# A change to a kernel

A Trainium2 kernel in Tile. Each change is traced through the code before it is run; then its result is given, and at the end why.

## The inputs

From the reference program:

~~~python
D_MODEL = 1024
BATCH = 1
SEQ = 256
DEPTH = 2
CHUNK = 64
Q_BLOCK = 128
ROPE_BASE = 10000.0
LN_EPS = 1e-5
NEG = -1e30
RET_HEADS = 4
RET_DIM = 64
RET_W = RET_HEADS * RET_DIM
MLA_HEADS = 8
MLA_NOPE = 64
MLA_ROPE = 32
MLA_V = 64
MLA_Q_RANK = 256
MLA_KV_RANK = 128
MLA_W = MLA_HEADS * MLA_V
MLSTM_HEADS = 4
MLSTM_DIM = 64
MLSTM_W = MLSTM_HEADS * MLSTM_DIM
MLSTM_CONV = 4
MIX_W = RET_W + MLA_W + MLSTM_W
IN_SIZES = (RET_W, RET_W, RET_W, RET_W, MLA_Q_RANK, MLA_KV_RANK, MLA_ROPE, MLSTM_W, MLSTM_W, MLSTM_W, MLSTM_W, MLSTM_HEADS, MLSTM_HEADS)
IN_IS_VALUE = (False, False, True, False, False, False, False, False, False, True, False, False, False)
D_IN = sum(IN_SIZES)
D_FF = 2816
N_EXPERTS = 8
TOP_K = 2
D_FF_EXPERT = 3584
N_DENSE = (DEPTH + 1) // 2
N_MOE = DEPTH // 2
DN_ALPHA = (2 * DEPTH) ** 0.25
DN_BETA = (8 * DEPTH) ** -0.25
kernel_name = 'hybrid_retention_mla_mlstm_moe_block'
~~~

The reference program's inputs, by name, type and shape:

~~~text
x: float32 [1, 256, 1024]
w_in: float32 [2, 1024, 2472]
ret_gn_w: float32 [2, 256]
mla_q_norm_w: float32 [2, 256]
mla_w_uq: float32 [2, 256, 768]
mla_kv_norm_w: float32 [2, 128]
mla_w_ukv: float32 [2, 128, 1024]
mlstm_conv_w: float32 [2, 4, 512]
mlstm_conv_b: float32 [2, 512]
mlstm_b_i: float32 [2, 4]
mlstm_b_f: float32 [2, 4]
mlstm_gn_w: float32 [2, 256]
w_out: float32 [2, 1024, 1024]
ln1_w: float32 [2, 1024]
ln1_b: float32 [2, 1024]
ffn_w_gate: float32 [1, 1024, 2816]
ffn_w_up: float32 [1, 1024, 2816]
ffn_w_down: float32 [1, 2816, 1024]
moe_router: float32 [1, 1024, 8]
moe_w_gate: float32 [1, 8, 1024, 3584]
moe_w_up: float32 [1, 8, 1024, 3584]
moe_w_down: float32 [1, 8, 3584, 1024]
ln2_w: float32 [2, 1024]
ln2_b: float32 [2, 1024]
~~~

## The kernel

This version passes the check below. Parts that the changes do not touch are left out, as marked.

~~~python
import math
from contextlib import ExitStack
import numpy as np
import concourse.bass as bass
import concourse.tile as tile
from concourse import mybir
from concourse.bass import ds
from concourse._compat import with_exitstack
F32 = mybir.dt.float32
F32R = mybir.dt.float32r
BF16 = mybir.dt.bfloat16
I32 = mybir.dt.int32
AF = mybir.ActivationFunctionType
OP = mybir.AluOpType
AX = mybir.AxisListType
P = 128
S = 256
D = 1024
KT = D // P
# ... lines 20 to 31 left out
MHL, MHM = 6, 4
# ... lines 33 to 38 left out
BEHF = 1
FINE = 8
BEHR = 0
KEEP = {2, 4, 6, 7, 8, 10, 11, 12, 13, 14, 19, 25, 26, 27, 29, 31, 33, 36, 38, 40, 44, 46, 54, 56, 59, 61, 63, 64, 67, 69, 74, 75, 78, 84, 85, 86, 87, 88, 90, 97, 101, 103, 106, 108, 110, 112, 113, 115, 116, 117, 119, 122, 123, 124, 125, 129, 131, 132, 135, 137, 139, 142, 144, 146, 147, 149, 150, 152, 157, 159, 162, 165, 169, 171, 173, 175, 177, 178, 179, 182, 183, 185, 187}
BEHL = ((0, 0), (0, 1), (1, 0))
WR = (20, 55, 90)
XPOOL = ((0, 0), (0, 1), (1, 1))
RSH = (0, 1)
RXS = (1,)
CF = 0
WF = 0
WM = 5
WARM_NS = 60
W0 = 25
W00 = 60
LT = 1
LX = 11
W1 = 0
FDN = 7
WHERE = [None] * 4 + ["e1r"] * 5 + ["wp"] * (MHL - MHM) + ["eb"] * NEB
ONCE = ["xg0", "xg1", "xp"]
XG = ["xg%d" % i for i in (0, 2, 0, 2, 1, 3, 1, 3)]
CAP = 128
HALF = CAP // 2
GAPS = 32, 160, 160
SGM, HTB, OHB = 2, 1, 1
NS = D_FE // 512
ORDER = [(0, 4), (1, 5), (2, 6), (3, 7)]
UNITS = [(e, s) for pair in ORDER for s in range(NS) for e in pair]
LATS = [{
        "ln": 25450, "conv": 10850, "lf": 4300, "scan": 1800, "soft": 5750, "copy": 1150, "dw": 3950, "cw": 150,
        "norm": 7150, "cell": 14450, "center": 7150, "turned": 400, "top": 3550, "latent": 6600, "gif": 400,
        "latent_free": 10500, "turn_free": 1000, "c": 650, "ur_free": 1700, "pcl_free": 0, "u": 50,
        "conv_free": 5800, "mqk": 8650, "v_free": 1050, "v": 1700, "up_free": 0, "qk": 2950, "vm_free": 100,
        "vm": 250, "pt_free": 1250, "att_free": 4750, "att": 0, "cell_free": 650, "rot_free": 850, "rqk": 3700,
        "rv_free": 0, "rv": 1200, "ret_free": 14450, "ln_skip": 300, "p_latent": 0, "p_conv": 11, "p_rot": 9,
        "p_out": 9, "p_proj": 12, "p_gates": 2, "p_up": 2, "p_att": 10, "p_cell": 2, "p_cell_out": 8, "p_ret": 2,
        "p_ret_out": 9},
    {
        "ln": 106150, "conv": 2250, "lf": 3800, "scan": 12000, "soft": 4500, "copy": 1750, "dw": 2650, "cw": 5500,
        "norm": 7300, "cell": 22500, "center": 3150, "turned": 1450, "top": 2300, "latent": 5950, "gif": 650,
        "latent_free": 10400, "turn_free": 500, "c": 1450, "ur_free": 450, "pcl_free": 0, "u": 0,
        "conv_free": 6950, "mqk": 300, "v_free": 450, "v": 1400, "up_free": 2750, "qk": 2600, "vm_free": 1100,
        "vm": 1600, "pt_free": 1000, "att_free": 3250, "att": 500, "cell_free": 1150, "rot_free": 300, "rqk": 4700,
        "rv_free": 0, "rv": 1200, "ret_free": 140450, "ln_skip": 2000, "p_latent": 5, "p_conv": 3, "p_rot": 6,
        "p_out": 2, "p_proj": 12, "p_gates": 5, "p_up": 7, "p_att": 1, "p_cell": 9, "p_cell_out": 4, "p_ret": 2,
        "p_ret_out": 0}]
def host_constants():
# ... lines 87 to 104 left out
    for h in range(RH):
        g = math.log(1.0 - 2.0 ** (-5.0 - h))
        d = np.where(diff >= 0, np.exp(np.maximum(diff, 0) * g) * 0.125, 0.0).astype(f32)
        dec.append(d)
# ... lines 109 to 125 left out
    for k in KEPT + EARLY + [k for k in c if k not in KEPT + EARLY + LATE] + LATE:
        off[k] = (o, c[k].shape[1])
        o += c[k].shape[1]
        cols.append(c[k].astype(f32))
# ... lines 130 to 143 left out
        self.time = None
    def fire(self, drv, dt):
        self.time = drv.t + dt
class Driver:
# ... lines 148 to 158 left out
    def add(self, prio, gen):
        self.n += 1
        self.chains.append([prio, self.n, gen, W(), self.t])
    def free(self, dt):
        self.released.append(self.t + dt)
    def ready(self, c):
        w = c[3]
        r = c[4] + w.dt
        for e in w.ev:
            if e.time is None:
# ... lines 169 to 177 left out
    def run(self):
        while self.chains:
            when = [(self.ready(c), c) for c in self.chains]
            now = [c for r, c in when if r <= self.t]
            if not now:
                self.t = min(r for r, _ in when)
# ... lines 184 to 189 left out
            try:
                c[3] = next(c[2])
# ... lines 192 to 194 left out
class Feed:
    def __init__(self):
        self.pieces, self.there, self.places, self.ahead = [], [], {}, AHEAD
        self.halves, self.done, self.behind, self.conv, self.free = [], 0, [], CONV, 0
    def add(self, *pieces, place=None):
        self.pieces += [(f, place) for f in pieces]
    def load(self, n):
        while n > 0 and self.pieces:
            f, place = self.pieces[0]
            if place is not None and place not in self.places:
                return
            self.pieces.pop(0)
            piece = Piece(self, f(*([self.places[place]] if place else [])))
            self.there.append(piece)
            n -= 1
    def next(self):
        self.load(self.ahead + 1 - len(self.there))
        return self.there.pop(0)
    def split(self, n):
        while self.done < min(n, len(self.halves)):
# ... lines 215 to 219 left out
class Piece:
    def __init__(self, feed, make):
        self.feed, self.make, self.out, self.n = feed, make, [None, None], len(feed.halves)
        feed.halves += [(self, 0), (self, 1)]
    def __getitem__(self, i):
        self.feed.split(self.n + i + 1 + self.feed.conv)
        return self.out[i]
@with_exitstack
def tile_hybrid_block(
    ctx: ExitStack, tc: tile.TileContext,
    x, x_t, w_in, mla_w_uq, mla_w_ukv, small, vecs, w_out, ln1_w, ln1_b, ffn_wg, ffn_wu, ffn_wd,
    router, moe_wg, moe_wu, moe_wd, ln2_w, ln2_b, cst, out, stop=None, dbg=None,
):
    nc = tc.nc
    pe, act, dve, pool, sp = nc.tensor, nc.scalar, nc.vector, nc.gpsimd, nc.sync
    def enter(*a, **k):
        return ctx.enter_context(tc.tile_pool(*a, **k))
    def gap(pl, n, tag):
        pl.tile([P, n // 4], F32, tag=tag, bufs=1, name=tag)
    ring = enter(name="ring", bufs=NRING)
    whl = enter(name="whl", bufs=MHL)
    bigp = enter(name="bigp", bufs=4)
# ... lines 242 to 245 left out
    def big(shape, dtype=F32R):
        return bigp.tile([P] + shape, dtype, tag="big", name="big")
# ... lines 248 to 257 left out
    def piece(src, a, b, by_col=False, pair=None, raw=None, cut=None, fine=False):
# ... lines 259 to 268 left out
        elif cut is None:
            sp.dma_start(wv, src)
        else:
            sp.dma_start(wv[:, :a // 2], src[:, :a // 2])
            cut.append(lambda: sp.dma_start(wv[:, a // 2:], src[:, a // 2:]))
        def half(i):
# ... lines 275 to 281 left out
            with ExitStack() as st:
                for i_ in feed.behind if feed.done > feed.free else ():
                    st.enter_context(tc.issue_after(i_))
                if feed.done - 1 in KEEP:
                    st.enter_context(tc.issue_after(next(j for j in reversed(nc.cur_bb.bb.instructions) if j.engine == dve.engine)))
                for c in ([(slice(None), j) for j in range(a_)] if a_ > 1 else [(slice(None), slice(None), slice(j * 512, j * 512 + 512)) for j in range(2)]) if fine else [slice(None)]:
                    act.copy(hv[c], src_[c])
# ... lines 289 to 294 left out
    def next_pair(moe=False):
        if moe and len(pairs) > MHM:
            routes["spare"] = ["wp%d" % i for i in pairs[MHM:]]
            del pairs[MHM:]
        pairs.append(pairs.pop(0))
# ... lines 300 to 304 left out
    feed = Feed()
    cuts = []
    def mm3(ps, s, m, first, last):
        pe.matmul(ps, s[0], m[0], start=first, stop=False)
        pe.matmul(ps, s[0], m[1], start=False, stop=False)
        pe.matmul(ps, s[1], m[0], start=False, stop=last)
    def mm3r(ps, s, m, first, last):
        pe.matmul(ps, s[0], m[0], start=first, stop=False)
        pe.matmul(ps, s[1], m[0], start=False, stop=False)
        pe.matmul(ps, s[0], m[1], start=False, stop=last)
    def split_from_psum(hi, lo, ps):
        act.copy(hi, ps)
        dve.tensor_tensor(lo, ps, hi.bitcast(F32), op=OP.subtract)
    def warm(n, of=None):
        pz = bank()
        of = ident.bitcast(BF16) if of is None else of
        for _ in range(n):
# ... lines 322 to 325 left out
    def transposed_x(xT, t):
        for half in range(2):
            pt = bank()
            for j in range(4):
                k = half * 4 + j
                pe.transpose(pt[:, j * P:(j + 1) * P], x_sb[:, t, k * P:(k + 1) * P], ident)
            v = pt.rearrange("p (j n) -> p j n", j=4)
            split_from_psum(xT[0][:, half * 4:half * 4 + 4, t * P:(t + 1) * P],
                            xT[1][:, half * 4:half * 4 + 4, t * P:(t + 1) * P], v)
    def rstd_of(mp, dst, var, n, more=None):
        v = mp.tile([P, n], F32, tag="rs_v", bufs=3, name="rs_v")
        t_ = mp.tile([P, n], F32, tag="rs_t", bufs=3, name="rs_t")
        if more is None:
# ... lines 339 to 343 left out
        for _ in range(3):
# ... lines 345 to 371 left out
    def norm_shift(t, rs, lb, src=None, done=None):
        src = x_sb[:, t] if src is None else src
# ... lines 374 to 378 left out
    def bcast_row(mp, src, n, tag, bufs=1):
# ... lines 380 to 383 left out
    def new_xT(part):
        xTs[part] = [big([KT, S]) for _ in range(2)]
        return xTs[part]
    def turn_x(part):
        def f(t):
            if t == 0:
                new_xT(part)
            transposed_x(xTs[part], t)
        return f
    def mixer_weights(l):
# ... lines 394 to 397 left out
        def by_channel(c0):
            return [lambda: piece(win[:, :, c0:c0 + 256], KT, 256)]
        feed.add(*by_token(0, 424, cuts if l == 0 else None), *by_channel(424), *by_channel(680), *by_token(936, 512), *by_channel(1448),
                 *by_channel(1704), *by_token(1960, 512))
        feed.add(*[lambda k0=k0: piece(wo[:, k0:k0 + 2], 2, D, pair=pair_in_one) for k0 in (2, 4)])
        feed.add(*[lambda k0=k0: piece(wo[:, k0:k0 + 2], 2, D) for k0 in (6, 0)])
# ... lines 404 to 412 left out
    def mixer(l, mq, ml, tabs, then):
        LAT = LATS[l]
        drv = Driver()
        early = ExitStack()
        mp = early.enter_context(phase("m%da" % l))
# ... lines 418 to 420 left out
        qT, kT = [big([MH, S], F32)[:96] for _ in range(2)]
# ... lines 422 to 428 left out
        def m3(ps, s, m, first, last):
            mm(ps, s[0], m[0], first, False)
            mm(ps, s[0], m[1], False, False)
            mm(ps, s[1], m[0], False, last)
        def m3r(ps, s, m, first, last):
            mm(ps, s[0], m[0], first, False)
            mm(ps, s[1], m[0], False, False)
            mm(ps, s[0], m[1], False, last)
        def take(name="pm"):
            drv.taken += 1
            return bank(name)
# ... lines 440 to 476 left out
        if l == 0:
            xv2 = x_t.rearrange("(k p) n -> p k n", p=P)
            xr = ring.tile([P, PIECE], F32, tag="w", name="xr").rearrange("p (k n) -> p k n", k=KT)
            for j in range(4):
                hs_ = slice(2 * j, 2 * j + 2)
                sp.dma_start(xr[:, hs_], xv2[:, hs_])
                act.copy(xT[0][:, hs_], xr[:, hs_])
                dve.tensor_tensor(xT[1][:, hs_], xr[:, hs_], xT[0][:, hs_].bitcast(F32), op=OP.subtract)
                if j % 2 == 0:
                    feed.load(1)
                else:
                    cuts.pop()()
# ... lines 489 to 492 left out
        if l == 0:
            feed.load(1)
            cme, pc, rows = mixer_tables(0, mp, ml)
            sp.dma_start(ck, cst[:, :_NKEPT])
        for n in range(2):
            feed.load(1)
# ... lines 499 to 506 left out
        def next_piece():
            used[0] += 1
            for f in hooks.pop(used[0], []):
                f()
            return feed.next()
        def token_group(n, together, done):
            yield W(banks=2)
            outs = [take() for _ in range(2)]
            pcs = []
            order = [(t, k) for k in range(KT) for t in range(2)] if together else [(t, k) for t in range(2) for k in range(KT)]
            for t, k in order:
                if k // 4 >= len(pcs):
                    pcs.append(next_piece())
# ... lines 520 to 524 left out
                m3(outs[t][:, :n], xs(k, t), (p_[0][:, k % 2], p_[1][:, k % 2]), k == 0, k == KT - 1)
                if k == KT - 1:
                    done(t, outs[t])
                yield W()
        def channel_group(done):
            yield W(banks=1)
            pcs = next_piece()
            ps = take()
            for k in range(KT):
                for j in range(2):
                    p_ = pcs[k // 4]
                    m3r(ps[:, j * S:(j + 1) * S], [q[:, k % 4, j * P:(j + 1) * P] for q in p_],
                        (xT[0][:, k], xT[1][:, k]), k == 0 and j == 0, k == KT - 1 and j == 1)
                if k == KT - 1:
# ... lines 539 to 545 left out
        def latent(t, ps):
# ... lines 547 to 550 left out
            act.activation(sq, ps[:, :256], AF.Square, scale=1.0 / 16, accum_out=ss[:, 0:1])
            act.activation(sq[:, :128], ps[:, 256:384], AF.Square, scale=128 ** -0.5, accum_out=ss[:, 1:2])
            rs = ml.tile([P, 2], F32, tag="ssr", bufs=2, name="ssr")
            rstd_of(ml, rs, ss, 2)
            if (l, t) in BEHL:
                feed.behind = [nc.cur_bb.bb.instructions[-1]]
# ... lines 557 to 572 left out
            pt = take()
            for j in range(4):
                tr(pt[:, j * P:(j + 1) * P], cn[:, j * P:(j + 1) * P], ident)
            tsl = slice(t * P, (t + 1) * P)
            for j in range(2):
                act.mul(cqT[:, j, tsl], pt[:, j * P:(j + 1) * P], pc[:, 20 + j:21 + j])
            act.mul(ckT[:, tsl], pt[:, 256:384], pc[:, 22:23])
            dve.tensor_copy(kT[64:, :, tsl], pt[64:96, None, 384:512].to_broadcast([32, MH, P]))
# ... lines 581 to 585 left out
        def gates():
# ... lines 587 to 590 left out
            act.activation(lf, lf, AF.Exp, scale=-1.0)
# ... lines 592 to 594 left out
            pu = take()
            mm(pu[:4, :S], lf[:, 0], ntri, True, False)
            mm(pu[:4, P:S], lf[:, 1], ntri[:, :P], False, False)
            mm(pu[:4, :P], gif[:, 0, 0], ident, False, False)
            mm(pu[:4, P:S], gif[:, 1, 0], ident, False, True)
            ur = ml.tile([4, S], F32, tag="t1", bufs=T1, name="ur")
            mr = ml.tile([4, S], F32, tag="t1", bufs=T1, name="mr")
            dve.tensor_copy(ur, pu[:4, :S])
            dve.tensor_copy(nselr, C("nsel"))
            dve.tensor_tensor_scan(mr, ur, ur, -3.0e38, op0=OP.max, op1=OP.max)
            act.copy(mrs[:4, :S], mr)
            dve.tensor_tensor(mrs[32:36, :S], mr, mrs[:4, :S].bitcast(F32), op=OP.subtract)
            act.copy(mrs[:4, S:], mrs[:4, P:S].bitcast(F32))
            act.copy(mrs[32:36, S:], mrs[32:36, P:S].bitcast(F32))
            drv.free(LAT["ur_free"])
            yield W(dt=LAT["scan"], banks=1)
            pcl = take()
# ... lines 612 to 620 left out
            pv = pcl[:, :16].rearrange("p (t g h) -> p t g h", t=2, g=2)
            dve.tensor_copy(uc, pv[:, :, 0])
            act.activation(emt, pv[:, :, 1], AF.Exp)
# ... lines 624 to 627 left out
        def conv_done(g):
            def done(ps):
                drv.add(LAT["p_conv"], conv(g, ps))
            return done
        def conv(g, ps):
            y = mp.tile([P, 2, S], F32, tag="t2", bufs=T2, name="y")
            th = mp.tile([P, 2, S], F32, tag="t2", bufs=T2, name="th")
            for j in range(2):
                c = 2 * g + j
                src = ps[:, j * S:(j + 1) * S]
                act.activation(y[:, j], src, AF.Identity, scale=pc[:, 12 + c:13 + c], bias=pc[:, 16 + c:17 + c])
# ... lines 639 to 645 left out
            yield W(dt=LAT["conv"])
            act.activation(th, y, AF.Tanh, scale=0.5)
# ... lines 648 to 656 left out
        def cell_values_done(t, ps):
            act.copy(vaug[:, t, :, :64], ps[:, :256].rearrange("p (h e) -> p h e", h=4))
            act.activation(og[:, t], ps[:, 256:], AF.Tanh, scale=0.5)
# ... lines 660 to 663 left out
        def up():
            yield W(ev=ev_c, banks=2)
            prs = []
            for j in range(2):
                pr = take()
# ... lines 669 to 671 left out
                act.copy(raw, pr[:, :S])
                prs.append((pr, raw))
                yield W()
            for j in range(2):
                yield W(banks=1)
                pn = take()
# ... lines 678 to 681 left out
                for r in range(2):
                    act.copy(qT[:64, 4 * j + r:4 * j + r + 3:2], pn[64 * r:64 * r + 64].rearrange("p (i n) -> p i n", i=2))
                drv.free(LAT["up_free"])
                yield W(banks=1)
                pk = take()
# ... lines 687 to 701 left out
            for t in range(2):
                yield W(banks=1)
                pvm = take()
                mm(pvm, ckT[:, t * P:(t + 1) * P], ukv[:, 512:], True, True)
                act.copy(vm[:, t], pvm)
# ... lines 707 to 709 left out
        ev_att = [Ev() for _ in range(6)]
        scale = 96 ** -0.5
        units = [(0, 0), (0, 1), (1, 0), (1, 1), (1, 2), (1, 3)]
        def attention():
            while units:
                t, g = units.pop(0)
# ... lines 716 to 719 left out
                ps = take()
# ... lines 721 to 727 left out
                dve.tensor_scalar(mx[:, :nh], mx[:, :nh], -scale, None, op0=OP.mult)
# ... lines 729 to 731 left out
                for i in range(nh):
                    act.activation(prv[:, i], pv3[:, i], AF.Exp, scale=scale, bias=mx[:, i:i + 1], accum_out=sm[:, i:i + 1])
# ... lines 734 to 740 left out
                act.copy(pT, ps)
                yield W(dt=LAT["copy"], ev=[ev_vm])
# ... lines 743 to 750 left out
                split_from_psum(aT[0][:, k0:k0 + n2, t * P:(t + 1) * P], aT[1][:, k0:k0 + n2, t * P:(t + 1) * P],
# ... lines 752 to 757 left out
        def merged(src, dst, t, ev):
            pt = take()
            for j in range(2):
                tr(pt[:, j * P:(j + 1) * P], src[:, j * P:(j + 1) * P], ident)
            if t == 0:
                dst["all"] = mq.tile([P, 2, 2, 2, P], F32R, tag=dst["tag"], name="mT")
            dst[t] = [dst["all"][:, t, i] for i in range(2)]
            split_from_psum(dst[t][0], dst[t][1], pt[:, :256].rearrange("p (j n) -> p j n", j=2))
            drv.free(LAT["att_free"])
            ev.fire(drv, LAT["att"])
        def norm(src, wgts, dst, evs, lat):
# ... lines 769 to 777 left out
            for t in range(2):
# ... lines 779 to 784 left out
                os_.append(of)
# ... lines 786 to 791 left out
        ev_dw = [Ev() for _ in range(4)]
        def cell():
            while heads:
                h = heads.pop(0)
                j = h // 2
                yield W(banks=1, ev=[ev_u])
                ps = take()
# ... lines 799 to 815 left out
        def cell_out():
            yield W(banks=2, ev=ev_dw + [ev_v])
            pss = [take() for _ in range(2)]
# ... lines 819 to 831 left out
            for _ in range(2):
# ... lines 833 to 843 left out
        def rotation(g, ps):
            raw = mp.tile([P, 2, S], F32, tag="t2", bufs=T2, name="rraw")
            act.copy(raw, ps.rearrange("p (j n) -> p j n", j=2))
            yield W(dt=LAT["copy"])
# ... lines 848 to 859 left out
        def retention_values_done(t, ps):
            act.copy(rv[:, t], ps[:, :256])
            act.activation(rg[:, t], ps[:, 256:], AF.Tanh, scale=0.5)
# ... lines 863 to 868 left out
        ev_ar = [Ev() for _ in range(4)]
        def retain():
            while rheads:
                h = rheads.pop(0)
                yield W(banks=1, ev=ev_rqk)
                ps = take()
# ... lines 875 to 884 left out
        def retain_out():
            yield W(banks=1, ev=ev_ar + [ev_rv])
            ps = take()
            pv = ps.rearrange("p (t h e) -> p t h e", t=2, h=4)
            for h in range(4):
                hs = slice(h * 64, (h + 1) * 64)
                weigh(lambda t: pv[:, t, h], ars[h], rv[:, 0, hs], rv[:, 1, hs])
            drv.free(LAT["ret_free"])
            ev_ret[0].fire(drv, 0)
            yield from norm(lambda t, h: pv[:, t, h], [rg[:, 0], rg[:, 1]], rT, ev_rT, LAT["norm"])
# ... lines 895 to 905 left out
        def output(t):
            if t == 0:
                for k0 in range(2):
                    lwb.append(bcast_row(mq, (ln1_w, ln1_b)[k0][l], D, "m4", 2))
            yield W(banks=2)
            pmix = [take("pmix") for _ in range(2)]
# ... lines 912 to 915 left out
            for n in range(4):
# ... lines 917 to 925 left out
                if len(wo_pcs) <= n:
                    wo_pcs.append(next_piece())
# ... lines 928 to 944 left out
            if t == 1:
                feed.split_more(AT_END)
            residual_norm(mq, t, pmix, *lwb)
            if t == 1 and BEH:
                feed.behind = [nc.cur_bb.bb.instructions[-1]]
# ... lines 950 to 953 left out
        def end_early():
            yield W(ev=ev_att + ev_cell + ev_ret)
            early.close()
            if l == 1:
                m1s.close()
                feed.places["e1r"] = e1r.enter_context(phase("e1r"))
                feed.load(len(WHERE) + len(ONCE) - len(feed.there))
# ... lines 961 to 965 left out
        for _ in range(3):
            drv.add(LAT["p_att"], attention())
        for _ in range(2):
# ... lines 969 to 976 left out
    def ffn_weights():
# ... lines 978 to 980 left out
        for f2 in range(D_FF // 256):
            for w in (wg, wu):
                feed.add(lambda w=w, f2=f2: piece(w[:, :, f2 * 256:(f2 + 1) * 256], KT, 256, by_col=f2 > 0))
            feed.add(lambda pl, f2=f2: piece(wd[:, 2 * f2:2 * f2 + 2], 2, D, pair=pair_of(pl, FDN)), place="f0")
    def ffn(mp, then):
# ... lines 986 to 992 left out
        def down(t, hT, pw):
            for h in range(2):
                if seen[t] == 0:
                    acc[t][h] = bank("acc")
                mm3(acc[t][h], [q[:, t * P:(t + 1) * P] for q in hT],
                    [q[:, 0, h * 512:(h + 1) * 512] for q in pw], seen[t] == 0, seen[t] == nf - 1)
            seen[t] += 1
        def split(dst, src):
            act.copy(dst[0], src)
# ... lines 1002 to 1005 left out
        hTs = [new_h() for _ in range(2)]
        feed.conv = CF
        pg, pu, pdn = feed.next(), feed.next(), feed.next()
        sgs = []
        for t in range(2):
            if t == 1:
                warm(WF)
                transposed_x(xT, t)
                if BEHF:
                    feed.behind = [nc.cur_bb.bb.instructions[-1]]
                feed.conv = CONV
            ps = bank()
            for j, pw in enumerate((pg, pu)):
                for k in range(KT):
                    mm3(ps[:, j * S:(j + 1) * S], [q[:, k, t * P:(t + 1) * P] for q in xT],
                        [q[:, k % 4] for q in pw[k // 4]], k == 0, k == KT - 1)
            sg = mp.tile([P, S], F32, tag="sg", bufs=3, name="sg")
            act.activation(sg, ps[:, :S], AF.Silu)
            dve.tensor_tensor(sg, sg, ps[:, S:], op=OP.mult)
            sgs.append(sg)
        todo = []
        for f2 in range(1, nf // 2):
            if f2 == 3:
                bias = bias_logits(mp)
            if f2 in (3, 6):
                next(bias)
            prev = pdn
            pg, pu, pdn = feed.next(), feed.next(), feed.next()
            for i in range(2):
                ft = 2 * f2 + i
                ps = bank()
                for j, pw in enumerate((pg, pu)):
                    for k in range(KT):
                        mm3r(ps[:, j * S:(j + 1) * S], [q[:, k] for q in pw[i]],
                             (xT[0][:, k], xT[1][:, k]), k == 0, k == KT - 1)
                sg = mp.tile([P, S], F32, tag="sg", bufs=3, name="sg")
                hT = new_h()
                act.activation(sg, ps[:, :S], AF.Silu)
                dve.tensor_tensor(sg, sg, ps[:, S:], op=OP.mult)
                split(hT, sg)
                if ft == 2:
                    for t in range(2):
                        pt = bank()
                        for n in range(2):
                            pe.transpose(pt[:, n * P:(n + 1) * P], sgs[t][:, n * P:(n + 1) * P], ident)
                        for n in range(2):
                            split([q[:, t * P:(t + 1) * P] for q in hTs[n]], pt[:, n * P:(n + 1) * P])
                    todo += [(0, 0, hTs[0], prev[0]), (1, 0, hTs[0], prev[0]), (0, 1, hTs[1], prev[1]), (1, 1, hTs[1], prev[1])]
                else:
                    late = []
                    for d in todo:
                        if d[0] == 1 and d[1] >= nf - HOLD:
                            late.append(d)
                        else:
                            down(d[0], *d[2:])
                    todo = late
                todo += [(t, ft, hT, pdn[i]) for t in range(2)]
        feed.load(feed.ahead)
        for t in range(2):
            for d in todo:
                if d[0] == t:
                    down(t, *d[2:])
# ... lines 1068 to 1070 left out
    def moe_weights():
# ... lines 1072 to 1078 left out
        def add(src, a, b):
            where = place()
            fine = count[0] > 6 * len(UNITS) - FINE
            if where in ONCE:
                feed.add(lambda pl: piece(src, a, b, raw=(pl, "x" if where == "xp" else XG[ORDER[1][int(where[2])]]), pair=of_moe, fine=fine), place=where)
            elif where == "wp":
                spare[0] += 1
                feed.add(lambda pl, i=spare[0] % (MHL - MHM): piece(src, a, b, raw=(pl, routes["spare"][i]), pair=of_moe, fine=fine), place=where)
            elif where:
                feed.add(lambda pl: piece(src, a, b, raw="big" if where == "eb" else (pl, WHERE.count(where)), pair=of_moe, fine=fine), place=where)
            else:
                feed.add(lambda: piece(src, a, b, pair=of_moe, fine=fine))
# ... lines 1091 to 1096 left out
        def quarters(w):
# ... lines 1098 to 1103 left out
            def half(h):
                hv, lv = [q.rearrange("p (k n) -> p k n", k=2) for q in next_pair(True)]
                for k in range(2):
                    act.copy(hv[:, k], tv[:, k, h])
# ... lines 1108 to 1112 left out
        prev = None
        for e, s_ in UNITS:
            whole(wg[e], s_)
            whole(wu[e], s_)
            if prev:
                rows_(wd[prev[0]], prev[1])
            prev = (e, s_)
        add(wd[prev[0]][:, -4:-2], 2, D)
        feed.add(lambda: quarters(wd[prev[0]]))
# ... lines 1122 to 1125 left out
    slots = small_tile(4 * NE, "slots").rearrange("p (t e i) -> p t e i", t=2, i=2)
    slot = slots[:, :, :, 0]
    lgs = [(small_tile(NE, "lg%d" % t), small_tile(NE, "m8%d" % t)) for t in range(2)]
    routes = {}
    def split_x(t):
        xh, xl = routes["x"]
        for h in range(2):
            c = slice(h * 512, (h + 1) * 512)
            act.copy(xh[:, t, c], x_sb[:, t, c])
            (pool if (t, h) in XPOOL else dve).tensor_tensor(xl[:, t, c], x_sb[:, t, c], xh[:, t, c].bitcast(F32), op=OP.subtract)
    brow, crow = small_tile(NE, "brow"), small_tile(NE, "crow")
    def router_columns(pl):
        rt = pl.tile([P, KT, NE], F32, tag="rt", name="rt")
        act.dma_start(rt, router[0].rearrange("(k p) e -> p k e", p=P))
        return rt
    def route_tables(pl):
# ... lines 1142 to 1145 left out
        wcol = pl.tile([P, KT], F32, tag="wcol", name="wcol")
        act.dma_start(wcol, small[1][:, 31:])
        pool.tensor_tensor(rt, rt, wcol[:, :, None].to_broadcast([P, KT, NE]), op=OP.mult)
        routes["rt"], routes["tri"], routes["pool"] = rt, tri, pl
    def bias_logits(pl):
        cols = pl.tile([P, 2, KT], F32, tag="cols", name="cols")
        rt = router_columns(pl)
        shares = pl.tile([P, 2, NE, KT], F32, tag="shares", name="shares")
# ... lines 1154 to 1157 left out
        for a in range(2):
            pool.tensor_tensor(shares[:, a], rt.rearrange("p k e -> p e k"), cols[:, a, None].to_broadcast([P, NE, KT]), op=OP.mult)
# ... lines 1160 to 1163 left out
        act.copy(brow, pb[:, :NE])
        act.mul(crow, pb[:, NE:2 * NE], -1.0)
        yield
    def route(mp, t, mv, lw, lb):
        if t == 0:
            routes["xf"] = big([2, KT, P], F32)
            routes["x"] = [big([2, D]) for _ in range(2)]
            routes["pcm"] = bank()
        xf, pcm, rt, tri = routes["xf"][:, t], routes["pcm"], routes["rt"], routes["tri"]
        for half in range(2):
            pt = bank()
            for j in range(4):
                k = half * 4 + j
                pe.transpose(pt[:, j * P:(j + 1) * P], x_sb[:, t, k * P:(k + 1) * P], ident)
            act.copy(xf[:, half * 4:half * 4 + 4], pt.rearrange("p (j n) -> p j n", j=4))
# ... lines 1179 to 1182 left out
        for k in range(KT):
            pe.matmul(pl[:, :NE], xf[:, k], rt[:, k], start=(k == 0), stop=(k == KT - 1))
# ... lines 1185 to 1188 left out
        with tc.issue_after(nc.cur_bb.bb.instructions[-1]) if t in RSH else ExitStack():
# ... lines 1190 to 1205 left out
        if t == 1:
            again = routes["pool"].tile([P, NE], F32, tag="again", name="again")
            dve.tensor_scalar(again, pcm[:, 2 * NE:3 * NE], float(HALF), float(HALF), op0=OP.is_le, op1=OP.mult)
            dve.tensor_tensor(slots[:, :, :, 1], slot, again[:, None, :].to_broadcast([P, 2, NE]), op=OP.add)
            routes["last"] = nc.cur_bb.bb.instructions[-1]
            for t in range(2):
                with tc.issue_after(routes["sel"]) if t in RXS else ExitStack():
                    split_x(t)
    def moe(mp, free_order):
        nonlocal x_sb
        fold = mp.tile([P, HALF], F32R, tag="fold", name="fold")
# ... lines 1217 to 1219 left out
        feed.load(len(WHERE) + len(ONCE) - len(feed.there))
        def gather_places(two):
            return ([mp.tile([P, KT, 2, P], F32R, tag=XG[e], name="xg") for e in two],
                    mp.tile([P, 2, 2, P], F32R, tag="oh", bufs=OHB, name="oh"))
        first_places = gather_places(ORDER[0])
# ... lines 1225 to 1227 left out
        act.copy(fold, ident[:, HALF:])
        many = {}
        def load_counts(*es):
            for e in es:
                many[e] = nc.values_load(counts[:, e:e + 1], engines=[mybir.EngineType.PE], min_val=0, max_val=S)
# ... lines 1233 to 1236 left out
                gs = mp.tile([P, 1], F32, tag="gs", bufs=2, name="gs")
                dve.tensor_scalar(nm, m8[:, 0:1], -1.0, None, op0=OP.mult)
                act.activation(lg, lg, AF.Exp, bias=nm)
                dve.scalar_tensor_tensor(gate[:, t], lg, 1.0, sel[:, t], op0=OP.mult, op1=OP.mult, accum_out=gs)
                dve.reciprocal(gs, gs)
                dve.tensor_scalar(gate[:, t], gate[:, t], gs, None, op0=OP.mult)
        def fullest():
            mxr = mp.tile([2 * NE, 1], F32, tag="mxr", name="mxr")
            mxf = mp.tile([1, 1], F32, tag="mxf", name="mxf")
            cnt = mp.tile([1, NE], F32, tag="cnt", name="cnt")
            pmx = bank()
            pe.transpose(pmx[:2 * NE, :P], sf, ident)
            dve.tensor_reduce(mxr, pmx[:2 * NE, :P], axis=AX.X, op=OP.max)
            yield
            pe.transpose(pmx[:1, :2 * NE], mxr, ident[:2 * NE, :2 * NE])
            dve.tensor_reduce(mxf, pmx[:1, :2 * NE], axis=AX.X, op=OP.max)
            dve.tensor_copy(full, mxf)
            dve.tensor_reduce(cnt, pmx[:1, :2 * NE].rearrange("p (t e) -> p e t", t=2), axis=AX.X, op=OP.max)
            dve.tensor_copy(counts, cnt)
# ... lines 1256 to 1261 stand in the diff
                dve.tensor_tensor(oh[:, t].rearrange("p i (j s) -> p i j s", j=2),
                                  iota.rearrange("p (j s) -> p j s", j=2)[:, None].to_broadcast([P, 2, 2, HALF]),
                                  slots[:, t, two[0]:two[1] + 1:two[1] - two[0]][:, :, :, None].to_broadcast([P, 2, 2, HALF]), op=OP.is_equal)
            for i, e in enumerate(two):
                state[e] = [xg[i], None, None]
            yield
            for k in range(KT):
                ps = bank()
                for part, src in enumerate((xh, xl)):
                    for t in range(2):
# ... lines 1272 to 1279 stand in the diff
                ohT = mp.tile([P, S], F32R, tag="ohT", bufs=3, name="ohT")
                gsl = mp.tile([P, 1], F32, tag="gsl", bufs=3, name="gsl")
                for t in range(2):
# ... lines 1283 to 1290 stand in the diff
                yield
        z = {}
        hs = {}
        gapped = []
        tasks = []
        def little():
            while tasks:
                try:
                    next(tasks[0])
                    return
                except StopIteration:
                    tasks.pop(0)
        def products(e, todo):
            def plain():
                for ps, st, m, first, last in todo:
                    mm3(ps, (st[:, 0], st[:, 1]), m, first, last)
            if e not in many:
                plain()
                return
            with tc.If(many[e] > HALF) as cmp:
                plain()
            with cmp.Else():
                for part in range(2):
                    for ps, st, m, first, last in todo:
# ... lines 1315 to 1321 stand in the diff
                if k % 4 == 0:
# ... lines 1323 to 1346 stand in the diff
            with tc.If(many[e] > HALF) as cmp:
                for j in range(4):
                    pe.transpose(pt[:, j * P:(j + 1) * P], hs[e, s][:, j * P:(j + 1) * P], ident)
            with cmp.Else():
                for j in range(4):
                    for i in range(2):
                        c = j * P + i * HALF
                        pe.transpose(pt[:, c:c + HALF], hs[e, s][:HALF, j * P:(j + 1) * P], ident[:HALF, :HALF])
            if last:
                hT = mp.tile([P, 4, 2, P], F32R, tag=XG[5], name="hl")
            else:
                if not gapped:
                    gap(mp, GAPS[1], "gap1")
# ... lines 1360 to 1368 stand in the diff
            for j in range(2):
                pw = feed.next()
                last = (e, s, j) == (*UNITS[-1], 1)
                for i in range(2):
                    products(e, [(z[e][h], hT[:, 2 * j + k],
# ... lines 1374 to 1381 stand in the diff
            zb = mp.tile([P, 2, 2, 512], F32R, tag=XG[e], name="zb")
            def scale(h):
                zh, zl = zb[:, h, 0], zb[:, h, 1]
                act.mul(zh, zz[h], gsl)
                dve.scalar_tensor_tensor(zl, zz[h], gsl, zh.bitcast(F32), op0=OP.mult, op1=OP.subtract)
            def back(t, h, whole=None):
                ps = bank()
                if whole is None:
                    for part in range(2):
                        pe.matmul(ps, ohT[:, t * P:(t + 1) * P], zb[:, h, part], start=(part == 0), stop=(part == 1))
                else:
                    pe.matmul(ps, ohT[:, t * P:(t + 1) * P].bitcast(F32), whole, start=True, stop=True)
                ys = x_sb[:, t, h * 512:(h + 1) * 512]
                if sums is None:
                    dve.tensor_tensor(ys, ys, ps, op=OP.add)
                else:
# ... lines 1398 to 1405 stand in the diff
                    yield
            else:
                scale(0)
                zf = mp.tile([P, 512], F32, tag="sgm", bufs=SGM, name="zf")
                act.mul(zf, zz[1], gsl)
                for t in range(2):
                    back(t, 0)
                for t in range(2):
                    back(t, 1, zf)
        if BEHR is not None:
            feed.behind, feed.free = [routes["last"]], feed.done + BEHR
        first = gather(ORDER[0])
        for _ in range(KT + 1):
            next(first)
        gates()
# ... lines 1421 to 1445 stand in the diff
                    pool.tensor_tensor(x_sb[:, t], xh[:, t].bitcast(F32), xl[:, t].bitcast(F32), op=OP.add)
                    pool.tensor_scalar(x_sb[:, t], x_sb[:, t], ALPHA, None, op0=OP.mult)
            if s == 3 and e == ORDER[i_][0] and i_ + 1 < len(ORDER):
                tasks.append(gather(ORDER[i_ + 1]))
            if s > 1:
                little()
            prev = (e, s)
        lwb = big([PIECE], F32)
        lw, lb = lwb[:, :D], lwb[:, D:]
        for v, dst in ((ln2_w, lw), (ln2_b, lb)):
# ... lines 1456 to 1465 stand in the diff
            for e in range(NE):
                oh = mp.tile([P, 2, P], F32, tag="oh", bufs=OHB, name="oh2")
                for t in range(2):
                    dve.tensor_scalar(oh[:, t], iota, float(CAP), slot[:, t, e:e + 1], op0=OP.add, op1=OP.is_equal)
                xg = mp.tile([P, KT, P], F32, tag="xg0", name="xg2")
                for k in range(KT):
                    ps = bank()
                    n = 0
                    for src in (xh, xl):
                        for t in range(2):
                            pe.matmul(ps[:, :P], src[:, t, k * P:(k + 1) * P].bitcast(F32), oh[:, t], start=(n == 0), stop=(n == 3))
                            n += 1
                    act.copy(xg[:, k], ps[:, :P])
                z2_ = mp.tile([P, 2, 512], F32, tag="xg2", name="z2")
                z2 = [z2_[:, h] for h in range(2)]
                for h in range(2):
                    dve.memset(z2[h], 0.0)
                with tc.For_i(0, D_FE, P) as f0:
                    wg_ = ring.tile([P, PIECE], F32, tag="w", name="wgx")
                    wu_ = ring.tile([P, PIECE], F32, tag="w", name="wux")
                    wd_ = ring.tile([P, PIECE], F32, tag="w", name="wdx")
                    wgv = wg_[:, :D].rearrange("p (k f) -> p k f", k=KT)
                    wuv = wu_[:, :D].rearrange("p (k f) -> p k f", k=KT)
# ... lines 1489 to 1492 left out
                    for j, wv in enumerate((wgv, wuv)):
                        for k in range(KT):
                            pe.matmul(ps[:, j * P:(j + 1) * P], wv[:, k], xg[:, k], start=(k == 0), stop=(k == KT - 1))
                    hT = mp.tile([P, 512], F32, tag="sgm", bufs=SGM, name="hT2")[:, :P]
                    act.activation(hT, ps[:, :P], AF.Silu)
                    dve.tensor_tensor(hT, hT, ps[:, P:2 * P], op=OP.mult)
                    for h in range(2):
                        po = bank()
                        pe.matmul(po, hT, wd_[:, h * 512:(h + 1) * 512], start=True, stop=True)
                        dve.tensor_tensor(z2[h], z2[h], po, op=OP.add)
                pt = bank()
                ohT = mp.tile([P, S], F32, tag="ohT", bufs=3, name="ohT2")
                gsl = mp.tile([P, 1], F32, tag="gsl", bufs=3, name="gsl2")
                for t in range(2):
                    pe.transpose(pt[:, t * P:(t + 1) * P], oh[:, t], ident)
                for t in range(2):
                    pe.matmul(pt[:, S:S + 1], oh[:, t], gate[:, t, e:e + 1], start=(t == 0), stop=(t == 1))
                act.copy(ohT, pt[:, :S])
                dve.tensor_copy(gsl, pt[:, S:S + 1])
                for h in range(2):
                    dve.tensor_scalar(z2[h], z2[h], gsl, None, op0=OP.mult)
                    for t in range(2):
                        ps = bank()
                        pe.matmul(ps, ohT[:, t * P:(t + 1) * P], z2[h], start=True, stop=True)
# ... lines 1517 to 1522 left out
        var = [mp.tile([P, 2], F32, tag="lnvar", bufs=2, name="lnvar") for _ in range(2)]
        for t in range(2):
# ... lines 1525 to 1527 left out
            for h in range(2):
                act.activation(bank(), x_sb[:, t, h * 512:(h + 1) * 512], AF.Square, bias=mean[:, 0:1], scale=D ** -0.5, accum_out=var[t][:, h:h + 1])
# ... lines 1530 to 1536 left out
    def phase(name, side="left"):
        return tc.tile_pool(name=name, bufs=1, side=side, reuse_waits="tile")
    act.preload_act_table_set("exp_and_others")
    order = ctx.enter_context(ExitStack())
    order.enter_context(tc.manual_schedule(engines={mybir.EngineType.PE}))
# ... lines 1542 to 1548 left out
    e1r, m1s = ExitStack(), ExitStack()
    with phase("m1r", "right") as mr:
        tabs = mixer_tables(1, m1s.enter_context(phase("m1s")), mr)
        with phase("f0") as mp:
            feed.places["f0"] = mp
            ffn(mp, turn_x("m1"))
        dump("x1", x_sb)
        ctx.enter_context(e1r)
# ... lines 1557 to 1559 left out
    with phase("e1", "right") as mp:
        feed.places["e1"] = feed.places["eb"] = feed.places["xg0"] = feed.places["xg1"] = mp
        feed.places["wp"], feed.places["xp"] = whl, xpool
        moe(mp, order.close)
def host_layout(a):
# ... lines 1565 to 1568 left out
    d["w_in"] = np.concatenate([w[:, :, i:j] for _, i, j in cut], -1)
# ... lines 1570 to 1573 left out
    per_channel = [a["mlstm_conv_w"].reshape(DEPTH, 16, P), a["mlstm_conv_b"].reshape(DEPTH, 4, P),
                   a["mla_q_norm_w"].reshape(DEPTH, 2, P), a["mla_kv_norm_w"].reshape(DEPTH, 1, P), a["ln1_b"].reshape(DEPTH, KT, P), a["ln1_w"].reshape(DEPTH, KT, P)]
# ... lines 1576 to 1583 left out
def kernel(**inputs):
# ... lines 1585 to 1589 left out
    for name, a in host_layout({n: np.asarray(v) for n, v in inputs.items()}).items():
        arrays[f"in_{name}_dram"] = a
        args.append(nc.dram_tensor(f"in_{name}_dram", a.shape, mybir.dt.from_np(a.dtype), kind="ExternalInput").ap())
    for i, (shape, dtype) in enumerate(_OUTS):
        dt = mybir.dt.from_np(np.dtype(dtype))
        args.append(nc.dram_tensor(f"out_{i}_dram", shape, dt, kind="ExternalOutput").ap())
# ... lines 1596 to 1599 left out
~~~

## The check

Each version is built for the chip and then run in the instruction-level simulator with its race detector on. The run must end, and the outputs must be finite and agree with the reference within bounds. A version can fail by a data race, a semaphore race, a deadlock, NaN or inf, wrong values, a read of memory that it has not written, or a refusal by the build. The simulator fills memory that was never written with NaN and refuses most reads of bytes that still belong to an earlier tile. Tile gives a tile its slot at its first write; tiles of one tag take their slots in the order in which the code first writes them, while other ready work may be reordered; a deadlock over slots is found when the kernel is built.

## Change 1, to the kernel above

~~~diff
--- before.py
+++ after.py
@@ -1256,6 +1256,18 @@
             yield
             load_counts(*ORDER[0])
         state = {}
+        waiting = None
+        def soon(f):
+            if True:
+                f()
+            else:
+                waiting.append(f)
+        def soon_one():
+            if waiting:
+                waiting.pop(0)()
+        def soon_all():
+            while waiting:
+                waiting.pop(0)()
         def gather(two):
             xg, oh = first_places if two == ORDER[0] else gather_places(two)
             for t in range(2):
@@ -1272,8 +1284,10 @@
                         pe.matmul(ps[:, part * S:(part + 1) * S], src[:, t, k * P:(k + 1) * P],
                                   oh[:, t].rearrange("p i s -> p (i s)"), start=(t == 0), stop=(t == 1))
                 pv = ps.rearrange("p (a i s) -> p a i s", a=2, i=2)
-                act.copy(xg[0][:, k], pv[:, :, 0])
-                dve.tensor_copy(xg[1][:, k], pv[:, :, 1])
+                def take(k=k, pv=pv):
+                    act.copy(xg[0][:, k], pv[:, :, 0])
+                    dve.tensor_copy(xg[1][:, k], pv[:, :, 1])
+                soon(take)
                 yield
             for i, e in enumerate(two):
                 pt = bank()
@@ -1283,8 +1297,10 @@
                     pe.transpose(pt[:, t * P:(t + 1) * P], oh[:, t, i].bitcast(F32), ident)
                 for t in range(2):
                     pe.matmul(pt[:, S:S + 1], oh[:, t, i].bitcast(F32), gate[:, t, e:e + 1], start=(t == 0), stop=(t == 1))
-                act.copy(ohT, pt[:, :S])
-                dve.tensor_copy(gsl, pt[:, S:S + 1])
+                def take(pt=pt, ohT=ohT, gsl=gsl):
+                    act.copy(ohT, pt[:, :S])
+                    dve.tensor_copy(gsl, pt[:, S:S + 1])
+                soon(take)
                 state[e][1:] = [ohT, gsl]
                 if two != ORDER[0]:
                     load_counts(e)
@@ -1315,7 +1331,7 @@
                         both = st.rearrange("p a s -> p (a s)")[:, HALF:HALF + P]
                         pe.matmul(ps, both, m[part], start=first and part == 0,
                                   stop=last and part == 1)
-        def half_mm(e, after=None):
+        def half_mm(e, after={}):
             xg = state[e][0]
             ps = bank()
             for k in range(0, KT, 2):
@@ -1323,24 +1339,25 @@
                     pcs = feed.next()
                 m = pcs[k % 4 // 2]
                 products(e, [(ps, xg[:, k + i], [q[:, i] for q in m], k + i == 0, k + i == KT - 1) for i in range(2)])
-                if k == 2 and after:
-                    after()
-            if e not in many:
-                return ps, None
-            low = mp.tile([P, 512], F32R, tag="sgm", bufs=SGM, name="low")
-            act.copy(low[HALF:], ps[HALF:])
-            return ps, low
+                soon_one()
+                after.get(k // 2, lambda: None)()
+            return ps, [] if e in many else None
+        def lower(ps, low):
+            if low is not None:
+                low.append(mp.tile([P, 512], F32R, tag="sgm", bufs=SGM, name="low"))
+                act.copy(low[0][HALF:], ps[HALF:])
         def folded(e, ps, low):
             if low is not None:
+                low, = low
                 with tc.If(many[e] <= HALF) as cmp:
                     pe.matmul(ps[:HALF], fold[HALF:], low[HALF:], start=False, stop=True, skip_group_check=True)
                 with cmp.Else():
                     pe.matmul(ps[:HALF, :8], fold[:HALF], fold[:HALF, :8], start=False, stop=True, skip_group_check=True)
-        def hidden(e, s, pg, pu):
-            sg = mp.tile([P, 512], F32, tag="sgm", bufs=SGM, name="sgm")
-            act.activation(sg, pg, AF.Silu)
-            dve.tensor_tensor(sg, sg, pu, op=OP.mult)
-            hs[e, s] = sg
+        def hidden(e, s, pg):
+            hs[e, s] = mp.tile([P, 512], F32, tag="sgm", bufs=SGM, name="sgm")
+            act.activation(hs[e, s], pg, AF.Silu)
+        def hidden_times(e, s, pu):
+            dve.tensor_tensor(hs[e, s], hs[e, s], pu, op=OP.mult)
         def turn(e, s):
             last = (e, s) == UNITS[-1]
             pt = bank()
@@ -1360,9 +1377,9 @@
                 hT = mp.tile([P, 4, 2, P], F32R, tag="hT", bufs=HTB, name="hT")
                 if not gapped:
                     gapped.append(gap(mp, GAPS[2], "gap2"))
-            split_from_psum(hT[:, :, 0], hT[:, :, 1], pt.rearrange("p (j s) -> p j s", j=4))
             hs[e, s] = hT
-        def down(e, s, between=None):
+            return lambda: split_from_psum(hT[:, :, 0], hT[:, :, 1], pt.rearrange("p (j s) -> p j s", j=4))
+        def down(e, s, after={}):
             if s == 0:
                 z[e] = [bank("z") for _ in range(2)]
             hT = hs.pop((e, s))
@@ -1374,8 +1391,8 @@
                                   [q[:, k] for q in pw[h]] if last else [q[:, 0, h * 512:(h + 1) * 512] for q in pw[k]],
                                   s == 0 and j == k == 0, s == NS - 1 and j == k == 1)
                                  for k, h in ([(0, i), (1, i)] if last else [(i, 0), (i, 1)])])
-                if between and j == 0:
-                    between()
+                    soon_one()
+                    after.get(2 * j + i, lambda: None)()
         def scatter(e, sums=None):
             _, ohT, gsl = state.pop(e)
             zz = z.pop(e)
@@ -1398,8 +1415,9 @@
                     dve.scalar_tensor_tensor(ys, ys, 1.0, ps, op0=OP.mult, op1=OP.add, accum_out=sums[t][:, h:h + 1])
             if sums is None:
                 for h in range(2):
-                    scale(h)
+                    soon(lambda h=h: scale(h))
                 yield
+                soon_all()
                 for t in range(2):
                     for h in range(2):
                         back(t, h)
@@ -1421,25 +1439,35 @@
         tasks.append(fullest())
         tasks.append(first)
         prev = None
+        waiting = []
+        inner = ExitStack()
+        inner.enter_context(tc.manual_schedule(engines={mybir.EngineType.Activation, mybir.EngineType.DVE}))
+        feed.conv = MHM - 1
         for i_, (e, s) in [(i // (2 * NS), u) for i, u in enumerate(UNITS)]:
+            if s == 0:
+                soon_all()
+            end = (e, s) == UNITS[-1]
             pg, low_g = half_mm(e)
             little()
+            split_hidden = turn(*prev) if prev else lambda: None
+            pu, low_u = half_mm(e, {0: split_hidden, 1: lambda: lower(pg, low_g), 3: lambda: folded(e, pg, low_g)})
+            little()
             if prev:
-                turn(*prev)
-            pu, low_u = half_mm(e, lambda: folded(e, pg, low_g))
-            little()
-            def finish():
-                folded(e, pu, low_u)
-                hidden(e, s, pg, pu)
-                if (e, s) == UNITS[-1]:
-                    turn(e, s)
-            if prev:
-                down(*prev, finish)
+                def product():
+                    folded(e, pu, low_u)
+                    hidden(e, s, pg)
+                    if end:
+                        hidden_times(e, s, pu)
+                down(*prev, {0: lambda: lower(pu, low_u), 1 if end else 2: product,
+                             3: (lambda: turn(e, s)()) if end else lambda: hidden_times(e, s, pu)})
                 if prev[1] == NS - 1:
                     tasks.append(scatter(prev[0]))
                     little()
             else:
-                finish()
+                lower(pu, low_u)
+                folded(e, pu, low_u)
+                hidden(e, s, pg)
+                hidden_times(e, s, pu)
             if (e, s) == (0, 2):
                 x_sb = xpool.tile([P, 2, D], F32, tag="x", name="x_sb")
                 for t in range(2):
@@ -1456,10 +1484,12 @@
             sp.dma_start(dst, bass.AP(tensor=v.tensor, offset=v[1].offset, ap=[[0, P], [1, D]]))
         while tasks:
             little()
+        soon_all()
         down(*prev)
         sums = [mp.tile([P, 2], F32, tag="sums", bufs=2, name="sums") for _ in range(2)]
         for _ in scatter(prev[0], sums):
             pass
+        inner.close()
         free_order()
         v = nc.values_load(full, min_val=0, max_val=S)
         with tc.If(v > CAP):
~~~

### Trace

1. Hunks in order.
 - `waiting = None` and the helpers `soon`, `soon_one`, `soon_all`. Python only.
 - `gather`: the copies into `xg` go through `soon(take)`.
 - `gather`: the copies into `ohT` and `gsl` (tags `"ohT"` and `"gsl"`, `bufs=3`) go through `soon(take)`.
 - `half_mm` takes a dict of callbacks. `low` (tag `"sgm"`, `SGM` = 2) moves to `lower`.
 - `hidden` is cut into `hidden` (ACT) and `hidden_times` (DVE).
 - `turn` returns its split as a lambda. `hT` has `HTB` = 1.
 - `down` takes a dict keyed 0 to 3.
 - `scatter` uses `soon` for `scale` and calls `soon_all`.
 - Main loop: `waiting = []`, a `manual_schedule` over Activation and DVE, `feed.conv = MHM - 1` = 3, reordered calls, and `inner.close()` after the last scatter.

2. Do the helpers lose work? `soon` tests `if True`, so `f()` runs at once and `waiting` is never appended to. `soon_one` and `soon_all` test `if waiting`, which is false for `None` and for `[]`. The lambdas and `take` bind their loop variables by default argument, and run at once anyway. Nothing is dropped.

3. The weight pairs under `feed.conv = 3`. `pcs[k % 4 // 2]` calls `feed.split(self.n + i + 1 + 3)`, so asking for half h converts up to half h+3. `next_pair(True)` leaves `MHM` = 4 pairs, so h+3 takes the pair of h-1. In `half_mm` each half is fetched and then used by `products` before the next fetch. In `down`, pass i touches only `pw[i]`, for the last unit too, since h = i there. The reads of h-1 precede the overwrite in program order, and Tile tracks that dependency. The body of `split` is left out, but the count fits.

4. `"sgm"` with two slots, one middle trip. The previous `sgm` is read by the transposes in `turn(*prev)`. `lower(pg, low_g)` runs at key 1 and `folded(e, pg, low_g)` reads it at key 3. `lower(pu, low_u)` runs at key 0 of `down`, then `product` at key 2 folds `low_u` and `hidden` writes a new `sgm`. The first-write order is old sgm, low_g, low_u, new sgm. When low_u is written the old sgm has had its last reader, and when the new sgm is written low_g has had its last reader. Two slots are enough even in strict order. In the last unit `product` is at key 1 and `turn(e, s)()` at key 3, after `hidden_times`; the order holds.

5. `hT` with one slot. `turn(*prev)` creates it, and `split_hidden` first writes it at key 0 of the second `half_mm`. The preceding `hT` was read by `down` in the previous trip, all earlier. `down(*prev)` follows the split. The last `hl` takes `XG[5]` = `"xg3"`, which is also the slot of expert 7's `xg`; both `half_mm(7)` calls are over by then. That closes.

6. `low` as a list: `half_mm` returns `[]` when `e in many`, `lower` appends, and `folded` unpacks `low, = low`. `folded` always follows its `lower`. In trip (0,0) `prev` is None, and the `else` branch calls `lower`, `folded`, `hidden`, `hidden_times` in order. `low[HALF:]` is written by `act.copy(low[0][HALF:], ps[HALF:])` before `fold` multiplies it. No unwritten bytes are read.

7. `manual_schedule` pins ACT and DVE to code order, with PE already pinned by `order`. A strict order is safe only if no first write on ACT or DVE needs a slot whose last reader is written later in the code. The remaining tags whose lifetime spans several trips are `"ohT"` and `"gsl"`, both `bufs=3`. Can four be alive at once? Each expert's pair of tiles lives from its gather to `state.pop(e)` and `back` in its scatter, and two experts are gathered together.

8. Run the tasks by hand. `gather` yields once after `oh`, 8 times in the k loop, and once per expert: next 10 writes the first expert's `ohT`, next 11 the second's. For `ORDER[0]` = (0,4), `range(KT + 1)` does 9 before the loop. `fullest` ends and the two remaining steps write `ohT` number 1 (expert 0) and number 2 (expert 4) in trip (4,0). An extra task in unseen lines could only shift this slightly.

9. The second gather, (1,5), is appended at `if s == 3 and e == ORDER[i_][0]`, that is at the end of trip (0,3). `if s > 1: little()` does next 1 there. Each later trip has three `little` calls.
 - (4,3): next 2, 3, 4.
 - (0,4): next 5, 6, 7.
 - (4,4): next 8, 9, then 10, which writes `ohT` number 3 for expert 1.
 - (0,5): the first `little` is next 11, which writes `ohT` number 4 for expert 5.

10. When is number 1 released? `NS` = 3584/512 = 7, and `if prev[1] == NS - 1: tasks.append(scatter(prev[0]))` fires for `prev` = (0,6), in trip (4,6). The readers `pe.matmul(ps, ohT[:, t * P:(t + 1) * P], ...)` are issued after that. Number 2 goes later still, and number 3 belongs to expert 1, not yet begun. So at (0,5) all three `"ohT"` slots are held, and the first reader that can free one lies four trips later in the code.

11. Before the change `act.copy(ohT, pt[:, :S])` could be put off: only PE was pinned, and other ready ACT work (weight copies, Silu) could pass it until scatter(0) had run. Now ACT is pinned, so the copy of number 4 stands at ACT's head. Behind it on ACT are the next `act.copy(hv[c], src_[c])` conversions, `lower`, and the Silu of (0,5) and after. PE must multiply with those weights and transposed hiddens to reach `down(0,6)` and `back` for expert 0. So ACT waits for a slot, the slot waits for PE in (4,6) and (1,0), and PE waits for ACT.

12. Can deferral rescue it? Step 2 showed `soon` runs `f` at once. `gsl` has the same count on DVE: `dve.tensor_copy(gsl, pt[:, S:S + 1])` is a fourth tile with three slots, and DVE is pinned too. `inner.close()` comes only after the final scatter, so the pinning covers (0,5). Tile's semaphores cannot open a cycle of slots.

13. Remaining places. `scale` and `hidden_times` use operand kinds already present in the old code. `act.copy(low[0][HALF:], ps[HALF:])` starts both operands at partition 64. No race is created, since Tile orders all of these accesses.

14. Weighing: the sgm, hT and weight-pair questions close. The fourth `ohT` and `gsl` against three slots, under a pinned ACT and DVE, is a cycle on every schedule and is found when the kernel is built, before any value is computed. The forecast is a deadlock.

Verdict before the run: it deadlocks (chance of passing: 8 in 100).

### Result

The version deadlocked.

~~~text
DeadlockException: Deadlock detected!
Tile ohT_7107 (needed by I-7113, InstTensorCopy from kernel.py::1301) is waiting for a slot of tag 'ohT' (without tag= or offset=, a tile's tag is its name) of pool 'e1' (bufs=3); all of that tag's slots are held by ohT_5107, ohT_5192, ohT_7027.
Tile w_7489 (needed by I-7490, InstDMACopy from kernel.py::270) is waiting for a slot of tag 'w' (without tag= or offset=, a tile's tag is its name) of pool 'e1r' (bufs=5); all of that tag's slots are held by w_6990, w_7046, w_7076, w_7420, w_7452.
Tile w_7599 (needed by I-7600, InstDMACopy from kernel.py::270) is waiting for a slot of tag 'wp1' of pool 'whl' (bufs=1); all of that tag's slots are held by w_7141.
Tile w_7632 (needed by I-7633, InstDMACopy from kernel.py::270) is waiting for a slot of tag 'wp0' of pool 'whl' (bufs=1); all of that tag's slots are held by w_7175.
Tile big_7664 (needed by I-7665, InstDMACopy from kernel.py::270) is waiting for a slot of tag 'big' (without tag= or offset=, a tile's tag is its name) of pool 'bigp' (bufs=4); all of that tag's slots are held by big_4610, big_4611, big_7208, big_7240.
Tile w_7731 (needed by I-7732, InstDMACopy from kernel.py::270) is waiting for a slot of tag 'w' (without tag= or offset=, a tile's tag is its name) of pool 'ring' (bufs=4); all of that tag's slots are held by w_7277, w_7307, w_7353, w_7387.
If the tiles on a line above must be live at the same time, raise bufs= for their tag or give some of them another tag.
  line 1626, in kernel: with _tile.TileContext(nc) as tc:
~~~

## Trying a fix

Steps 9 to 12 found it. `ohT_5107`, `ohT_5192` and `ohT_7027` belong to experts 0, 4 and 1; `ohT_7107` is expert 5's. The pinned Activation order set it off. The repair places expert 5's `ohT` and `gsl` behind expert 0's scatter, adding no slot.

~~~diff
--- before.py
+++ after.py
@@ -1257,4 +1257,5 @@
             load_counts(*ORDER[0])
         state = {}
+        kept = []
         waiting = None
         def soon(f):
@@ -1290,5 +1291,5 @@
                 soon(take)
                 yield
-            for i, e in enumerate(two):
+            def turned(i, e):
                 pt = bank()
                 ohT = mp.tile([P, S], F32R, tag="ohT", bufs=3, name="ohT")
@@ -1303,7 +1304,12 @@
                 soon(take)
                 state[e][1:] = [ohT, gsl]
+                yield
+            for i, e in enumerate(two):
                 if two != ORDER[0]:
                     load_counts(e)
-                yield
+                if i and two != ORDER[0]:
+                    kept.append(turned(i, e))
+                else:
+                    yield from turned(i, e)
         z = {}
         hs = {}
@@ -1463,4 +1469,6 @@
                 if prev[1] == NS - 1:
                     tasks.append(scatter(prev[0]))
+                    tasks.extend(kept)
+                    kept.clear()
                     little()
             else:
~~~

Expert 5's pair of tiles is now written after the `back` calls of expert 0, so experts 4, 1 and 5 fill three slots; later pairs repeat this. The counts are still loaded before the halves need them. The single `oh` slot stays held until trip (1,0), while the next gather writes it only after (1,3). No space is added. The risk is another cycle under the pinned order, hidden behind this one, perhaps over banks or left-out lines. Chance of passing: 72 in 100.

The patched version passed the check.

The run confirms that the build finds no cycle over slots and that the check passes; the patched version was not run on a chip. The patch cures the fault for the check and keeps all pinning. It gives up preparing the second expert's `ohT` and `gsl` early. The forecast's trip (1,0) follows from the printed `yield` lines of `scatter` and the `little` calls; the next gather first writes `oh` in the last `little` of trip (1,3). `soon` still tests `if True`, so its deferral stays unused; no hunk was tested alone.

## Why change 1 failed

In the passing kernel only PE was under `manual_schedule`, so the copy into a fourth `ohT` could be put off while other ACT work passed it.

The rule comes from the code and the message: a pinned engine's first write cannot need a slot that only later code frees when that code depends on work pinned behind the write.

On a chip. The build stops while the instructions are being ordered, so no program exists and nothing reaches a chip.

The trace in hindsight. Steps 9 to 11 decided it, and they hold for the trips they list. Step 9's "Each later trip has three `little` calls" goes too far: trip (4,6) has four and trip (1,1) has two. Step 7 is wrong in two places. `xg` and `oh` also live across several trips, so "ohT" and "gsl" are not the only remaining tags of that kind; the message names neither `xg` nor `oh`. Its "safe only if" is too strict, since a later reader that does not depend on the work behind the blocked write can still free the slot. Step 12 is also right that `soon` defers nothing. The "gsl" half of step 12 has the same count, but the message does not name it and it was not run separately; the patched version moves it into `turned` with `ohT`. Step 3 rested on the left-out body of `split`, and step 8's "extra task" was a guess; neither bears on the verdict.

To carry over. When a change pins further engines to code order, count for each tag how many tiles are alive at once in code order, that is first written, on any engine, before the last reader of any of them appears in the code, generators and task queues included; a count above `bufs` deadlocks if the blocked write is on a pinned engine and every reader that could free one of the tag's slots depends on work pinned behind it.
